# A change to a kernel

A Trainium2 kernel in raw Bass. Each change is traced through the code before it is run; then its result is given, and at the end why.

## The inputs

From the reference program:

~~~python
D_MODEL = 2048
BATCH = 1
SEQ = 512
DEPTH = 2
GRID_W = 64
HEAD_DIM = 128
A_HEADS = 8
A_KV_HEADS = 2
B_HEADS = 4
B_Q_LORA = 512
B_KV_LORA = 256
B_NOPE = 128
B_ROPE = 64
B_V = 128
C_HEADS = 4
WIN_ROWS = 8
WIN_COLS = 16
D_MIX = A_HEADS * HEAD_DIM + B_HEADS * B_V + C_HEADS * HEAD_DIM
Q_BLOCK = 128
ROPE_THETA = 10000.0
NORM_EPS = 1e-6
IN_SPLITS = (
    A_HEADS * HEAD_DIM,
    A_KV_HEADS * HEAD_DIM,
    A_KV_HEADS * HEAD_DIM,
    A_HEADS * HEAD_DIM,
    B_Q_LORA,
    B_KV_LORA,
    B_ROPE,
    B_HEADS * B_V,
    C_HEADS * HEAD_DIM,
    C_HEADS * HEAD_DIM,
    C_HEADS * HEAD_DIM,
    C_HEADS * HEAD_DIM,
)
D_IN = sum(IN_SPLITS)
D_MIX_2 = D_MODEL
EPS = 1e-6
SWA_HEAD_DIM = 64
SWA_HEADS = D_MIX_2 // 2 // SWA_HEAD_DIM
SWA_KV_HEADS = 4
SWA_GROUP = SWA_HEADS // SWA_KV_HEADS
SWA_WIDTH = SWA_HEADS * SWA_HEAD_DIM
SWA_KV_WIDTH = SWA_KV_HEADS * SWA_HEAD_DIM
WINDOW = 128
ROT_DIM = SWA_HEAD_DIM // 4
ROPE_THETA_2 = 500000.0
SG_GROUPS = 8
def setup_inputs(seed=0):
    out = dict(first_inputs(seed))
    for name, value in second_inputs(seed + 1).items():
        if name != "x":
            out[name + "_2"] = value
    return out
def setup_inputs(seed=0):
    import zlib
    import numpy as np
    out = dict(_drawn_inputs(seed))
    spreads = {}
    factors = {'b_mod_2': 4.894,
     'g_post_2': 4.7,
     'swa_sinks_2': 37.338,
     'sg_b_2': 4.845,
     'sg_ln_g_2': 8.0,
     'sg_ln_b_2': 47.18,
     'gla_b_gate_2': 6.691,
     'gla_norm_g_2': 5.774}
    for name, (base, spread) in spreads.items():
        noise = np.random.default_rng([zlib.crc32(name.encode()), seed]).standard_normal(out[name].shape)
        drawn = base * np.exp(spread * noise) if base else spread * noise
        out[name] = __import__('jax').numpy.asarray(drawn.astype(out[name].dtype))
    for name, factor in factors.items():
        out[name] = (out[name] * factor).astype(out[name].dtype)
    return out
~~~

## The kernel

This version passes the check below. Parts that the changes do not touch are left out, as marked.

~~~python
from contextlib import ExitStack
import numpy as np
import concourse.bass as bass
from concourse import mybir
F32 = mybir.dt.float32
F32R = mybir.dt.float32r
I32 = mybir.dt.int32
ALU = mybir.AluOpType
ACT = mybir.ActivationFunctionType
AX = mybir.AxisListType
P = 128
SEQ = 512
TT = SEQ // P
DM = 2048
KC = DM // P
PW = 512
ND = KC // 2
RS, RH = 2, 4
NIN, NOUT = 12, DM // PW
NP = NIN + NOUT
EPS = 1e-6
HD = 128
A_H, A_KV, B_H, C_H = 8, 2, 4, 4
B_Q, B_KV, B_NOPE, B_ROPE, B_V = 512, 256, 128, 64, 128
GRID_W = 64
DIN1 = 5952
# ... lines 27 to 33 stand in the diff
RPB_R, RPB_C = 15, 31
RPB_P = 2 * GRID_W - 1
GM = 14
# ... lines 37 to 41 left out
LEVELS = 6
# ... lines 43 to 45 left out
class Count:
    def __init__(self, sem, per, credit=0):
        self.sem, self.per, self.credit = sem, per, credit
        self.made = 0
    def at(self, blk, l, n):
        return l * self.per[blk] + (self.credit + n + (2 * self.per[0] if blk else 0))
    def next(self):
        self.made += 1
        return self.sem
    def now(self, blk, l):
        return self.at(blk, l, self.made)
# ... lines 57 to 97 left out
def build(nc, io, only_first=False):
    with ExitStack() as ctx:
# ... lines 100 to 104 left out
        def sb(name, shape, dt=F32, at=None):
            size = int(np.prod(shape[1:])) * 4
            offset = place[0] if at is None else at
# ... lines 108 to 117 left out
        Y = sb("Y", [P, TT, DM])
# ... lines 119 to 122 left out
        zone = sb("zone", [P, 14336])
        wmod = sb("wmod", [P, 2, PW])
        mprod = sb("mprod", [P, PW])
        macc = sb("macc", [P, PW])
# ... lines 127 to 129 left out
        rows = sb("rows", [P, P])
# ... lines 131 to 135 left out
        rs = sb("rs", [P, 64])
# ... lines 137 to 155 left out
        PP, ZQ, ZT, ZK, ZV = 0, 4096, 8192, 10240, 12288
        def view(first, *shape, of=zone):
            size = int(np.prod(shape))
            names = "abcd"[:len(shape)]
            v = of[:, first:first + size]
            if len(shape) == 1:
                return v
            return v.rearrange(f"p ({' '.join(names)}) -> p {' '.join(names)}",
                               **{n: s for n, s in zip(names, shape)})
        xs = view(0, TT, DM)
# ... lines 166 to 171 stand in the diff
        XP = bank[4:8]
        MSUM = bank[7]
        rpb_dram = nc.dram_tensor("rpb_pad", (2 * C_H * RPB_R, RPB_P), F32, kind="Internal").ap()
        g_dram = nc.dram_tensor("rpb_tiles", (2, P, C_H, GM, GRID_W), F32, kind="Internal").ap()
        mod_dram = nc.dram_tensor("mod_rows", (2, 3 * DM), F32, kind="Internal").ap()
        x_dram = io["out"].rearrange("o (t p) d -> p (o t) d", p=P)
# ... lines 178 to 180 left out
        def count(name, per1, per2=None, credit=0):
            return Count(sem(name), (per1, per1 if per2 is None else per2), credit)
        boot_dma = sem("boot_dma")
        boot_rpb = sem("boot_rpb")
        boot_x = sem("boot_x")
        boot_pool = sem("boot_pool")
# ... lines 187 to 189 left out
        boot_g = sem("boot_g")
# ... lines 191 to 194 left out
        lin_done = count("lin_done", NP * TT, credit=1)
        lin_free = [count(f"lin_free{t}", NP, credit=1) for t in range(TT)]
# ... lines 197 to 204 left out
        exp_done = count("exp_done", UNITS, credit=2)
        turn_done = count("turn_done", UNITS, credit=4)
        pt_done = count("pt_done", UNITS, credit=2)
        pv_done = count("pv_done", UNITS, credit=4)
# ... lines 209 to 223 stand in the diff
        sink_in = count("sink_in", 0, 16)
        sg_in = count("sg_in", 0, 16 * 6)
# ... lines 226 to 236 left out
        gm_done = count("gm_done", 0, 28)
        ga_done = count("ga_done", 0, 24)
# ... lines 239 to 246 stand in the diff
        mod_sum = count("mod_sum", NIN, 0, credit=1)
        mod_ev = count("mod_ev", NIN, 0, credit=1)
        mod_row = count("mod_row", 16 * NIN, 0, credit=1)
        dve_link = count("dve_link", DVE_LINKS1, DVE_LINKS2)
        aside = {}
        def apart(eng):
            if eng not in aside:
                aside[eng] = sem(f"aside{len(aside)}")
            eng.sem_inc(aside[eng], 1)
# ... lines 256 to 288 left out
        def turn_job(srcs, width, dst, scale=1.0):
            return ("turn", srcs, width, dst, scale)
        def mm_job(groups, n, dst, scale=1.0):
# ... lines 292 to 361 left out
        def _(sp):
            def double(blk, l, p, j, w, col, width=PW):
                sp.wait_ge(lo_done.sem, lo_done.at(blk, l, p * ND + j + 1 - RS))
                apart(sp)
                src = w[bass.ds(l, 1), 2 * j * P:(2 * j + 2) * P, bass.ds(col, width)]
                sp.dma_start(stage[:, j % RS, :, 0:width], src.rearrange("o (a p) n -> p (o a) n", p=P))\
                  .then_inc(w_landed[j % RS].sem, 16)
            def mod_double(l, p, j):
                for k in (2 * j, 2 * j + 1):
                    sp.wait_ge(mod_used.sem, mod_used.at(0, l, p * KC + k + 1 - 2))
                    apart(sp)
                    src = io["w_mod_2"][bass.ds(l, 1), k * P:(k + 1) * P, bass.ds(p * PW, PW)]
                    sp.dma_start(wmod[:, k % 2, :], src.rearrange("o p n -> (o p) n"))\
                      .then_inc(mod_landed[k % 2].sem, 16)
            def in_panel(l, p, col, width=PW):
# ... lines 377 to 409 stand in the diff
                  .then_inc(small_in.sem, 16)
                sp.dma_start(rows[KC:KC + 4, :], io["b_q_norm"][bass.ds(l, 1), :].rearrange("o (k p) -> (o k) p", p=P))\
                  .then_inc(small_in.sem, 16)
                sp.dma_start(rows[KC + 4:KC + 6, :], io["b_kv_norm"][bass.ds(l, 1), :].rearrange("o (k p) -> (o k) p", p=P))\
                  .then_inc(small_in.sem, 16)
# ... lines 415 to 420 stand in the diff
                    in_panel(l, p, C_Q0 + p * PW)
                in_panel(l, 4, 0)
                sp.wait_ge(fin_done.sem, fin_done.at(0, l, 16))
                apart(sp)
                sp.dma_start(view(PP + 3072, 2 * TT * HD), io["rope_a"].rearrange("p a t d -> p (a t d)"))\
                  .then_inc(a_in.sem, 16)
                for n, name in enumerate(("a_q_norm", "a_k_norm")):
                    src = io[name][bass.ds(l, 1), :]
                    sp.dma_start(view(PP + 2560 + n * HD, HD), src.broadcast_to([P, HD])).then_inc(a_in.sem, 16)
# ... lines 430 to 434 left out
                sp.dma_start(view(PP, 4, 768), io["b_w_uq"][bass.ds(l, 1)].rearrange("o (k p) n -> p (o k) n", p=P))\
                  .then_inc(b_in.sem, 16)
                sp.dma_start(view(ZK, 2, 1024), io["b_w_ukv"][bass.ds(l, 1)].rearrange("o (k p) n -> p (o k) n", p=P))\
                  .then_inc(b_in.sem, 16)
                sp.dma_start(view(PP + 3072, 2 * TT * B_ROPE), io["rope_b"].rearrange("p a t d -> p (a t d)"))\
# ... lines 440 to 459 stand in the diff
            apart(sp)
# ... lines 461 to 464 left out
            sp.dma_start(freq[:, :], io["freq"].rearrange("(o f) -> o f", o=1).broadcast_to([P, ROT // 2]))\
              .then_inc(boot2_dma, 16)
# ... lines 467 to 474 stand in the diff
                apart(sp)
                rows_in(0, io["g_pre_2"][one, :])
                rows_in(16, mod_dram[one, 0:DM])
                rows_in(32, mod_dram[one, DM:2 * DM])
                rows_in(48, io["b_mod_2"][one, 0:DM])
                rows_in(64, io["b_mod_2"][one, DM:2 * DM])
                sp.dma_start(rows[80:80 + SG_G, :], io["sg_b_2"][one].rearrange("o g t -> (o g) t")).then_inc(small_in.sem, 16)
# ... lines 482 to 494 left out
                sp.dma_start(sg_wt, io["sg_w_2"][one].rearrange("o g t s -> t (o g) s")).then_inc(sg_in.sem, 16)
                spread(ln_g, io["sg_ln_g_2"][one, :], sg_in)
                spread(ln_b, io["sg_ln_b_2"][one, :], sg_in)
                sp.dma_start(gate_w[0:G_RANK, :], io["gla_w_gate_up_2"][one].rearrange("o r n -> (o r) n")).then_inc(sg_in.sem, 16)
                spread(gate_b, io["gla_b_gate_2"][one, :], sg_in)
                spread(gla_g, io["gla_norm_g_2"][one, :], sg_in)
                with sp.Fori(8, 11) as p:
                    for j in range(ND):
                        double(1, l, p, j, io["w_in_2"], (p - 7) * PW + SU0)
                for j in range(ND):
                    double(1, l, 11, j, io["w_in_2"], CG0, G_RANK)
                sp.wait_ge(prep.sem, prep.at(1, l, SG_READY + 1))
# ... lines 507 to 531 stand in the diff
            def panel(blk, l, p, width=PW, src=None, n0=0):
                if src is not None:
                    for k in range(4):
                        turns(blk, l, n0, k, src)
                for j in range(ND):
                    pe.wait_ge(lo_done.sem, lo_done.at(blk, l, p * ND + j + 1))
                    for a in range(2):
# ... lines 539 to 544 left out
                        for t in range(TT):
                            if k == 0:
                                pe.wait_ge(lin_free[t].sem, lin_free[t].at(blk, l, p))
# ... lines 548 to 561 left out
            def job(blk, l, n, jb):
                kind, parts, width, dst, scale = jb
# ... lines 564 to 608 left out
                pe.wait_ge(fin_done.sem, fin_done.at(blk, l, br["first"] + n))
# ... lines 610 to 691 left out
            def level_turns(l, g, level, t):
# ... lines 693 to 697 left out
                for w in range(2):
                    for hp in range(2):
                        src = qk_g[:, t, w, tok(hp)] if level == LEVELS else qke[:, s % 2, t % 2, w, tok(hp)]
# ... lines 701 to 817 left out
        def _(act):
# ... lines 819 to 840 left out
            def take_copy(dst, width=PW, blk=0):
                def go(l, p):
                    for t in (0, 2):
                        act.wait_ge(lin_done.sem, lin_done.at(blk, l, p * TT + t + 1))
                        act.activation(dst(t, p), LIN[t][:, 0:width], ACT.Copy).then_inc(lin_free[t].sem, 1)
                return go
            def take_tanh(blk=0):
                def go(l, p):
                    for t in range(TT):
                        act.wait_ge(lin_done.sem, lin_done.at(blk, l, p * TT + t + 1))
                        if t >= 2:
                            act.wait_ge(lin_free[t - 2].sem, lin_free[t - 2].at(blk, l, p + 1))
# ... lines 853 to 855 left out
            def mod_row_out(l, p):
# ... lines 857 to 860 left out
                act.dma_start(mod_dram[bass.ds(l, 1), bass.ds(p * PW, PW)], mrow[:, :]).then_inc(mod_row.sem, 16)
            def in_panel(l, p, take, **kw):
                panel(0, l, p, take, **kw)
                mod_row_out(l, p)
# ... lines 865 to 870 stand in the diff
                def go(k):
                    act.wait_ge(xp_done.sem, xp_done.at(blk, l, n0 + k + 1))
# ... lines 873 to 875 left out
            def turned_mod(l):
                def go(k):
                    act.wait_ge(xp_done.sem, xp_done.at(1, l, k + 1))
                    act.wait_ge(xp_free.sem, xp_free.at(1, l, k + 1 - 2))
                    act.activation(turn_tmp[:, k % 2, :], XP[k % 4][:, :], ACT.Identity, scale=cols[:, k:k + 1],
                                   bias=cols[:, KC + k:KC + k + 1]).then_inc(xp_hi.sem, 1)
# ... lines 882 to 900 left out
            def attention(blk, l, br):
                n = 4 * br["heads"]
                for i in range(n + 2):
                    if i < n:
                        exp(blk, l, br, i)
                    if i >= 2:
# ... lines 907 to 916 stand in the diff
            act.sem_inc(ajob_ev.sem, ajob_ev.credit)
            act.sem_inc(mod_row.sem, mod_row.credit)
# ... lines 919 to 930 stand in the diff
                in_panel(l, 2, take_copy(lambda t, p: v_c[:, t, :]))
                in_panel(l, 3, take_tanh())
                attention(0, l, BR_C)
                with act.Fori(4, 6) as p:
                    in_panel(l, p, take_copy(lambda t, p: zone[:, bass.ds(ZQ + t * 1024 + (p - 4) * PW, PW)]))
# ... lines 936 to 951 left out
            def gelu_between(l):
                def go(j):
# ... lines 954 to 956 left out
                    if j == 2:
                        for t in range(TT):
                            act.wait_ge(lin_free[t].sem, lin_free[t].at(1, l, 9))
                    act.wait_ge(gelu_dve.sem, gelu_dve.at(1, l, j - 2))
                    if j % 2 == 0:
                        act.activation(gelu_tmp, x.rearrange("p t n -> p (t n)"), ACT.Square).then_inc(gelu_act.sem, 1)
# ... lines 963 to 965 left out
            def take_decays(l, n, dst):
                act.wait_ge(ajob_done.sem, ajob_done.at(1, l, n + 1))
                act.activation(dst, OUTB[n % 2][:, 0:512], ACT.Exp).then_inc(ajob_ev.sem, 1)
            def gla(l):
# ... lines 970 to 973 left out
                for n in range(4):
                    if n >= 2:
                        act.wait_ge(prep.sem, prep.at(1, l, QC_READY + n + 1 - 2))
# ... lines 977 to 984 left out
                for g in range(4 * (LEVELS + 1)):
# ... lines 986 to 991 left out
                    k = pr * LEVELS + level + 2
# ... lines 993 to 1001 stand in the diff
                panel(1, l, 2, take_copy(lambda t, p: kv_s[:, t, :], blk=1))
                with act.Fori(3, 7) as p:
# ... lines 1004 to 1008 left out
                panel(1, l, 9, take_copy(lambda t, p: view(ZV, TT, PW)[:, t, :], blk=1), between=gelu_between(l))
# ... lines 1010 to 1012 left out
                out_panel(1, l, NIN, True, turned=turned_hi(1, l, KC, 0.5))
# ... lines 1014 to 1019 stand in the diff
                c = p * ND + j
                dve.wait_ge(hi_done.sem, hi_done.at(blk, l, c + 1))
                used, n = ring_free(p, j)
                dve.wait_ge(used.sem, used.at(blk, l, n))
                dve.tensor_tensor(wlo[:, j % RH, :, 0:width], stage[:, j % RS, :, 0:width],
                                  whi[:, j % RH, :, 0:width].bitcast(F32), ALU.subtract).then_inc(lo_done.sem, 1)
# ... lines 1026 to 1041 left out
            def take_copy(dst, width=PW, blk=0):
                def go(l, p):
                    for t in (1, 3):
                        dve.wait_ge(lin_done.sem, lin_done.at(blk, l, p * TT + t + 1))
                        dve.tensor_copy(dst(t, p), LIN[t][:, 0:width]).then_inc(lin_free[t].sem, 1)
                return go
            def take_gate(ycol, n, blk=0):
                def go(l, p):
                    for t in range(TT):
                        dve.wait_ge(tanh_done.sem, tanh_done.at(blk, l, n(p) * TT + t + 1))
                        dve.scalar_tensor_tensor(out=Y[:, t, bass.ds(ycol(p), PW)], in0=tanh_tmp[:, t % 2, :], scalar=1.0,
                                                 in1=LIN[t][:, :], op0=ALU.add, op1=ALU.mult)\
                           .then_inc(lin_free[t].sem, 1)
                return go
            def rsqrt(blk, l, n, width):
                v, y, a = (nv[:, i, 0:n] for i in range(3))
                dve.wait_ge(dve_link.sem, dve_link.now(blk, l))
                dve.tensor_scalar(v, ss[:, 0:n], 1.0 / width, EPS, ALU.mult, ALU.add).then_inc(dve_link.next(), 1)
# ... lines 1060 to 1078 left out
            def turned_lo(blk, l, n0, scale):
                def go(k):
                    dve.wait_ge(xp_hi.sem, xp_hi.at(blk, l, n0 + k + 1))
                    s = scale if isinstance(scale, float) else scale[:, k:k + 1]
                    dve.scalar_tensor_tensor(out=act_lo[:, k, :], in0=XP[k % 4][:, :], scalar=s,
                                             in1=act_hi[:, k, :].bitcast(F32), op0=ALU.mult, op1=ALU.subtract)\
                       .then_inc(xp_free.sem, 1)
                return go
# ... lines 1087 to 1094 left out
            def take_job(blk, l, n, jb):
                kind, parts, width, dst, scale = jb
                dve.wait_ge(job_done.sem, job_done.at(blk, l, n + 1))
                if kind == "turn":
                    src = JOB[n % 2][0:width, 0:sum(s.shape[0] for s in parts)]
                else:
                    src = JOB[n % 2][:, 0:width]
# ... lines 1102 to 1105 left out
            def row_max(blk, l, br, i):
# ... lines 1107 to 1110 left out
                if br["name"] == "C":
                    bias = g_c[:, h, 6 - 2 * t:14 - 2 * t, :].rearrange("p m k -> p (m k)")
                    apart(dve)
                    dve.tensor_tensor_reduce(s, s, bias, 1.0, -3.0e38, ALU.add, ALU.max, m).then_inc(dve_link.next(), 1)
# ... lines 1115 to 1120 left out
                elif br["name"] == "S":
                    w = P * len(tiles_of(br, i))
                    apart(dve)
                    dve.tensor_tensor_reduce(s[:, 0:w], s[:, 0:w], band[:, 2 * P - w:2 * P], 1.0, sinks[:, h:h + 1],
                                             ALU.add, ALU.max, m).then_inc(dve_link.next(), 1)
# ... lines 1126 to 1129 left out
            def finish(blk, l, br, i):
# ... lines 1131 to 1134 left out
                if br["name"] == "S":
                    total = den[:, u % 4:u % 4 + 1]
                    dve.tensor_tensor(total, sm[:, u % 4:u % 4 + 1], es[:, u % 4:u % 4 + 1], ALU.add).then_inc(dve_link.next(), 1)
# ... lines 1138 to 1151 left out
                        finish(blk, l, br, i - 3)
            def out_panel(blk, l, p, after, between=None, turned=None):
# ... lines 1154 to 1172 stand in the diff
                    dve.tensor_tensor(t2.rearrange("p h (a s f) -> p h a s f", a=2, s=2)[:, :, :, s, :],
                                      x.rearrange("p h (a s f) -> p h a s f", a=2, s=2)[:, :, :, 1 - s, :],
                                      sin.rearrange("p h (a s f) -> p h a s f", a=2, s=2)[:, :, :, s, :], ALU.mult).then_inc(dve_link.next(), 1)
                dve.wait_ge(dve_link.sem, dve_link.now(blk, l))
                return dve.tensor_tensor(x, t1, t2, ALU.add)
# ... lines 1178 to 1181 left out
            def a_sums(l, t):
                nh = A_H + A_KV
                sq = view(PP, nh, HD)
                if t == 0:
                    for i in range(TT):
                        dve.wait_ge(lin_free[i].sem, lin_free[i].at(0, l, 7))
# ... lines 1188 to 1192 left out
                dve.tensor_reduce(ss[:, t * nh:(t + 1) * nh], sq, AX.X, ALU.add).then_inc(dve_link.next(), 1)
            def a_rope(l, t):
# ... lines 1195 to 1205 left out
                for x, n, o in ((q, A_H, 0), (k, A_KV, A_H * HD)):
                    done = rope(0, l, x, view(PP + o, n, HD), view(PP + 1280 + o, n, HD),
                                over(rope_a[:, 0, t, :], n), over(rope_a[:, 1, t, :], n), 32)
                    if t == TT - 1 and n == A_KV:
                        done.then_inc(prep.sem, 1)
# ... lines 1211 to 1229 left out
            def b_between(l):
                junk = view(ZT + 1024, PW)
                def go(j):
                    if j == 2:
                        for t in range(TT):
                            dve.wait_ge(lin_free[t].sem, lin_free[t].at(0, l, 11))
                        for t in range(TT):
                            for x, o in ((cq_b[:, t, :], 0), (ckv_b[:, t, 0:B_KV], TT)):
                                dve.tensor_tensor_reduce(junk[:, 0:x.shape[-1]], x, x, float(B_Q // x.shape[-1]), 0.0,
                                                         ALU.mult, ALU.add, ss[:, o + t:o + t + 1]).then_inc(dve_link.next(), 1)
# ... lines 1240 to 1242 left out
                    elif j == 4:
                        for t in range(TT):
                            dve.tensor_scalar(cq_b[:, t, :], cq_b[:, t, :], rs[:, t:t + 1], None, ALU.mult).then_inc(dve_link.next(), 1)
                            dve.tensor_scalar(ckv_b[:, t, 0:B_KV], ckv_b[:, t, 0:B_KV], rs[:, TT + t:TT + t + 1], None,
                                              ALU.mult).then_inc(dve_link.next(), 1)
                    elif j == 5:
                        dve.wait_ge(b_in.sem, b_in.at(0, l, 48))
                        dve.wait_ge(dve_link.sem, dve_link.now(0, l))
                        rope(0, l, ckv_b[:, :, B_KV:B_CKV_W], view(PP + 3584, TT, B_ROPE), view(PP + 3840, TT, B_ROPE),
                             cos_b, sin_b, 16).then_inc(prep.sem, 1)
                return go
            dve.sem_inc(lo_done.sem, lo_done.credit)
            for c in lin_free:
                dve.sem_inc(c.sem, c.credit)
            for c in (xp_free, job_ev, fin_done, prep):
                dve.sem_inc(c.sem, c.credit)
            dve.wait_ge(boot_act, 1)
            dve.scalar_tensor_tensor(out=csil[:, :], in0=ctmp[:, :], scalar=1.0, in1=JOB[0][:, 0:KC],
# ... lines 1261 to 1274 stand in the diff
                        dve.wait_ge(g_in.sem, g_in.at(0, l, 16))
                        g = view(ZQ, C_H * GM, GRID_W)
                        dve.tensor_tensor(g, g, over(gmask[:, :], C_H * GM), ALU.add).then_inc(dve_link.next(), 1)
# ... lines 1278 to 1284 stand in the diff
                dve.wait_ge(dve_link.sem, dve_link.now(0, l))
                attention(0, l, BR_C)
                with dve.Fori(4, 6) as p:
                    panel(0, l, p, take_copy(lambda t, p: zone[:, bass.ds(ZQ + t * 1024 + (p - 4) * PW, PW)]))
# ... lines 1289 to 1306 left out
                for t in range(TT):
# ... lines 1308 to 1311 left out
                    if t == TT - 1:
                        done.then_inc(prep.sem, 1)
                    else:
                        done.then_inc(dve_link.next(), 1)
                dve.wait_ge(dve_link.sem, dve_link.now(0, l))
                for jb in JOBS_B3:
# ... lines 1318 to 1324 stand in the diff
                residual(0, l)
                assert dve_link.made == DVE_LINKS1, dve_link.made
# ... lines 1327 to 1347 left out
            def swa_rope(l):
                for t in range(TT):
                    dve.wait_ge(lin_free[t].sem, lin_free[t].at(1, l, 3))
# ... lines 1351 to 1415 left out
            def spatial(l):
# ... lines 1417 to 1422 left out
                for n in range(4):
                    dve.wait_ge(job_done.sem, job_done.at(1, l, 23 + n + 1))
                    for i in range(2):
                        g = 2 * n + i
                        tmp = view(PP + (n % 2) * PW + i * 256, TT, SG_C)
                        src = JOB[(23 + n) % 2][:, i * 256:(i + 1) * 256].rearrange("p (t c) -> p t c", t=TT)
# ... lines 1429 to 1440 left out
            def gla(l):
# ... lines 1442 to 1497 left out
                for g in range(4 * (LEVELS + 1)):
# ... lines 1499 to 1505 left out
                    for e in range(2):
                        dst = sacc[:, t, e, :] if level == 0 else stmp[:, g % 2, e, :]
# ... lines 1508 to 1514 left out
                for t in range(TT):
# ... lines 1516 to 1530 left out
                    dve.tensor_reduce(ss[:, t * G_H:(t + 1) * G_H], osq, AX.X, ALU.add).then_inc(dve_link.next(), 1)
# ... lines 1532 to 1539 left out
                for t in range(TT):
                    y = Y[:, t, Y_C:DM].rearrange("p (h v) -> p h v", h=G_H)
                    if t == TT - 1:
                        dve.wait_ge(dve_link.sem, dve_link.now(1, l))
                        dve.tensor_tensor(y, y, og[:, t, :, :], ALU.mult).then_inc(prep.sem, 1)
                    else:
# ... lines 1546 to 1553 stand in the diff
                dve.tensor_tensor(cols[:, 32:48], cols[:, 32:48], cols[:, 64:80], ALU.add).then_inc(dve_link.next(), 1)
                dve.tensor_tensor(cols[:, 16:32], cols[:, 16:32], cols[:, 48:64], ALU.add).then_inc(dve_link.next(), 1)
                dve.tensor_scalar(bias_c[:, :], cols[:, 80:88], 0.5, None, ALU.mult).then_inc(dve_link.next(), 1)
                dve.wait_ge(dve_link.sem, dve_link.now(1, l))
# ... lines 1558 to 1567 stand in the diff
                j0 = BR_S["j0"]
                dve.wait_ge(sink_in.sem, sink_in.at(1, l, 16))
# ... lines 1570 to 1577 left out
                panel(1, l, 9, take_copy(lambda t, p: view(ZV, TT, PW)[:, t, :], blk=1), between=gelu_between(l))
                panel(1, l, 10, take_copy(lambda t, p: vv_g[:, t, :], blk=1), next_width=G_RANK, between=norm_between(l))
                panel(1, l, 11, take_copy(lambda t, p: cg[:, t, :], G_RANK, blk=1), width=G_RANK)
                for t in range(TT):
                    dve.wait_ge(lin_free[t].sem, lin_free[t].at(1, l, NIN))
# ... lines 1583 to 1595 stand in the diff
        @block.gpsimd
        def _(pool):
# ... lines 1598 to 1604 stand in the diff
            pool.wait_ge(boot_dve, 2)
            def mod_panel(l, p):
                for k in range(KC):
                    m = p * KC + k
                    pool.wait_ge(mod_landed[k % 2].sem, mod_landed[k % 2].at(0, l, 16 * (p * (KC // 2) + k // 2 + 1)))
# ... lines 1610 to 1615 left out
                    apart(pool)
                    if k == 0:
                        pool.tensor_copy(macc[:, :], mprod[:, :]).then_inc(mod_added.sem, 1)
                    else:
                        pool.tensor_tensor(macc[:, :], macc[:, :], mprod[:, :], ALU.add).then_inc(mod_added.sem, 1)
                    pool.wait_ge(mod_added.sem, mod_added.at(0, l, m + 1))
            with pool.Fori(0, 2) as l:
                with pool.Fori(0, NIN) as p:
                    mod_panel(l, p)
            with pool.Fori(0, 2) as l:
                for g in range(4 * (LEVELS + 1)):
                    pr, level, i = g // (2 * LEVELS + 2), g // 2 % (LEVELS + 1), g % 2
# ... lines 1628 to 1634 left out
                    pool.tensor_tensor(acc, acc, stmp[:, g % 2, :, :], ALU.add).then_inc(ga_done.sem, 1)
# ... lines 1636 to 1639 left out
def kernel(**inputs):
# ... lines 1641 to 1648 left out
    io = {name: nc.dram_tensor(f"in_{name}", a.shape, mybir.dt.from_np(a.dtype), kind="ExternalInput").ap()
          for name, a in arrays.items()}
    io["out"] = nc.dram_tensor("out_0", (1, SEQ, DM), F32, kind="ExternalOutput").ap()
# ... lines 1652 to 1654 left out
~~~

## The check

Each version is built for the chip and then run in the instruction-level simulator with its race detector on. The run must end, and the outputs must be finite and agree with the reference within bounds. A version can fail by a data race, a semaphore race, a deadlock, NaN or inf, wrong values, a read of memory that it has not written, or a refusal by the build. The simulator fills memory that was never written with NaN and refuses most reads of bytes that still belong to an earlier tile.

## Change 1, to the kernel above

~~~diff
--- before.py
+++ after.py
@@ -27,7 +27,7 @@
 A_Q0, B_CQ0, B_CKV0, B_G0, C_Q0 = 0, 2560, 3072, 3392, 3904
 B_CKV_W = B_KV + B_ROPE
 LEAD = 2
-DVE_LINKS1, DVE_LINKS2 = 256, 383
+DVE_LINKS1, DVE_LINKS2 = 252, 380
 SC_A, SC_B, SC_C = HD ** -0.5, (B_NOPE + B_ROPE) ** -0.5, HD ** -0.5
 Y_B, Y_C = 1024, 1536
 UNITS = 64
@@ -166,6 +166,7 @@
         probs = view(PP, 4, SEQ)
         probsT = view(PP + 2048, 4, SEQ)
         tanh_tmp = view(ZT, 2, PW)
+        rpb_pad = view(ZV, RPB_P)
         bank = [ctx.enter_context(nc.psum_tensor(f"bank{i}", [P, 512], F32)) for i in range(8)]
         LIN, JOB, OUTB, SCORE, TURN = bank[0:4], bank[0:2], bank[2:4], bank[4:6], bank[6:8]
         PAST = [bank[0:2], bank[6:8]]
@@ -209,15 +210,15 @@
         fin_done = count("fin_done", UNITS, credit=2)
         sq_done = count("sq_done", TT + TT * NOUT, TT + TT * NOUT)
         tanh_done = count("tanh_done", 16, 16)
-        prep = count("prep", 11, 15, credit=TT)
+        prep = count("prep", 11, 14, credit=TT)
         XS_READY, A_READY, BTM_READY, QPE_READY = 0, 4, 5, 6
         XNEW = 7
         small_in = count("small_in", 16 * 3, 16 * 6)
         a_in = count("a_in", 16 * 3, 0)
         b_in = count("b_in", 16 * 3, 0)
         g_in = count("g_in", 16, 0)
-        S_READY, SG_READY, LA_READY, QC_READY, Y_READY, GB_READY = 4, 5, 6, 7, 9, 10
-        XNEW2 = 11
+        S_READY, SG_READY, LA_READY, QC_READY, Y_READY = 4, 5, 6, 7, 9
+        XNEW2 = 10
         boot2_dma = sem("boot2_dma")
         boot2_act = sem("boot2_act")
         boot2_dve = sem("boot2_dve")
@@ -239,8 +240,9 @@
         go_done = count("go_done", 0, TT)
         go_free = count("go_free", 0, TT)
         go_copied = count("go_copied", 0, TT)
-        end_in = count("end_in", 16 * 2, 16 * 4)
-        x_saved = count("x_saved", 16 * TT, credit=1)
+        end_in = count("end_in", 16, 16)
+        gain_in = count("gain_in", 16, 16 * 3)
+        x_saved = count("x_saved", 16 * TT)
         mod_landed = [count(f"mod_landed{s}", 16 * NIN * KC // 2, 0) for s in range(2)]
         mod_used = count("mod_used", NIN * KC, 0, credit=2)
         mod_added = count("mod_added", NIN * KC, 0)
@@ -377,33 +379,15 @@
                 for j in range(ND):
                     double(0, l, p, j, io["w_in"], col, width)
                     mod_double(l, p, j)
-            def out_panel(blk, l, p, w):
-                for j in range(ND):
+            def out_panel(blk, l, p, w, first=0, last=ND):
+                for j in range(first, last):
                     double(blk, l, p, j, w, (p - NIN) * PW)
-            sp.sem_inc(x_saved.sem, x_saved.credit)
+            def spread(dst, src, landed):
+                sp.dma_start(dst, src.broadcast_to([P, src.shape[-1]])).then_inc(landed.sem, 16)
+            sp.dma_start(rows[0:KC, :], io["c_2"].rearrange("o (k p) -> (o k) p", p=P)).then_inc(boot_dma, 16)
             for t in range(TT):
                 sp.dma_start(Y[:, t, :], x_in[:, t, :]).then_inc(boot_x, 16)
-            sp.dma_start(rows[0:KC, :], io["c_2"].rearrange("o (k p) -> (o k) p", p=P)).then_inc(boot_dma, 16)
             sp.dma_start(gmask[:, :], io["near_mask"]).then_inc(boot_dma, 16)
-            sp.wait_ge(boot_pool, 6)
-            pad = view(0, RPB_P)
-            sp.dma_start(pad[0:2 * C_H * RPB_R, 48:48 + RPB_C],
-                         io["c_rpb"].rearrange("l h r c -> (l h r) c")).then_inc(boot_rpb, 16)
-            sp.wait_ge(boot_rpb, 16)
-            sp.dma_start(rpb_dram, pad[0:2 * C_H * RPB_R, :]).then_inc(boot_rpb, 16)
-            sp.wait_ge(boot_x, 16 * TT)
-            for t in range(TT):
-                sp.dma_start(x_dram[:, t, :], Y[:, t, :]).then_inc(boot_x, 16)
-            sp.wait_ge(boot_rpb, 32)
-            for l in range(2):
-                for h in range(C_H):
-                    for rr in range(2):
-                        src = bass.AP(tensor=rpb_dram.tensor,
-                                      offset=((l * C_H + h) * RPB_R + 1 - rr) * RPB_P + GRID_W - 1,
-                                      ap=[[RPB_P, GM], [-1, GRID_W], [1, GRID_W]])
-                        sp.dma_start(g_dram[l, rr * GRID_W:(rr + 1) * GRID_W, h].rearrange("c m k -> m c k"), src).then_inc(boot_g, 16)
-            sp.wait_ge(boot_g, 16 * 16)
-            sp.wait_ge(boot_x, 32 * TT)
             sp.wait_ge(boot_pe, 1)
             with sp.Fori(0, 2) as l:
                 sp.dma_start(rows[0:KC, :], io["norm_pre"][bass.ds(l, 1), :].rearrange("o (k p) -> (o k) p", p=P))\
@@ -415,6 +399,7 @@
                 in_panel(l, 0, C_Q0)
                 sp.wait_ge(xp_done.sem, xp_done.at(0, l, KC))
                 apart(sp)
+                sp.wait_ge(boot_g, 16 * 16)
                 sp.dma_start(view(ZQ, C_H * GM * GRID_W),
                              g_dram[bass.ds(l, 1)].rearrange("o p h m k -> (o p) (h m k)")).then_inc(g_in.sem, 16)
                 with sp.Fori(1, 4) as p:
@@ -440,20 +425,16 @@
                   .then_inc(b_in.sem, 16)
                 in_panel(l, 10, B_CKV0, B_CKV_W)
                 in_panel(l, 11, B_G0)
-                out_panel(0, l, NIN, io["w_out"])
+                out_panel(0, l, NIN, io["w_out"], 0, LEAD)
                 sp.wait_ge(fin_done.sem, fin_done.at(0, l, UNITS))
                 apart(sp)
-                sp.wait_ge(x_saved.sem, x_saved.at(0, l, 0))
+                spread(view(ZT, DM), io["norm_post"][bass.ds(l, 1), :], gain_in)
+                out_panel(0, l, NIN, io["w_out"], LEAD)
+                sp.wait_ge(x_saved.sem, x_saved.at(0, l, 16 * TT))
                 apart(sp)
                 sp.dma_start(xs, x_dram).then_inc(end_in.sem, 16)
-                src = io["norm_post"][bass.ds(l, 1), :]
-                sp.dma_start(view(ZT, DM), src.broadcast_to([P, DM])).then_inc(end_in.sem, 16)
                 with sp.Fori(NIN + 1, NP) as p:
                     out_panel(0, l, p, io["w_out"])
-                for t in range(TT):
-                    sp.wait_ge(prep.sem, prep.at(0, l, XNEW + t + 1))
-                    apart(sp)
-                    sp.dma_start(x_dram[:, t, :], Y[:, t, :]).then_inc(x_saved.sem, 16)
             sp.wait_ge(mod_row.sem, mod_row.at(0, 2, 0))
             apart(sp)
             sp.wait_ge(mod_added.sem, mod_added.at(0, 2, 0))
@@ -467,8 +448,6 @@
             def rows_in(first, src):
                 n = src.shape[-1] // P
                 sp.dma_start(rows[first:first + n, :], src.rearrange("o (k p) -> (o k) p", p=P)).then_inc(small_in.sem, 16)
-            def spread(dst, src, landed):
-                sp.dma_start(dst, src.broadcast_to([P, src.shape[-1]])).then_inc(landed.sem, 16)
             with sp.Fori(0, 2) as l:
                 one = bass.ds(l, 1)
                 sp.wait_ge(job_ev.sem, job_ev.at(1, l, 0))
@@ -507,25 +486,19 @@
                 apart(sp)
                 sp.dma_start(gsum, io["gla_sums"]).then_inc(gla_in.sem, 16)
                 sp.dma_start(gmasks, io["gla_masks"]).then_inc(gla_in.sem, 16)
-                out_panel(1, l, NIN, io["w_out_2"])
+                out_panel(1, l, NIN, io["w_out_2"], 0, LEAD)
                 sp.wait_ge(prep.sem, prep.at(1, l, Y_READY + 1))
                 apart(sp)
-                sp.wait_ge(x_saved.sem, x_saved.at(1, l, 0))
+                spread(view(ZT, DM), mod_dram[one, 2 * DM:3 * DM], gain_in)
+                spread(view(ZV, DM), io["b_mod_2"][one, 2 * DM:3 * DM], gain_in)
+                spread(view(ZK, DM), io["g_post_2"][one, :], gain_in)
+                out_panel(1, l, NIN, io["w_out_2"], LEAD)
+                sp.wait_ge(x_saved.sem, x_saved.at(1, l, 16 * TT))
                 apart(sp)
                 sp.dma_start(xs, x_dram).then_inc(end_in.sem, 16)
-                spread(view(ZT, DM), mod_dram[one, 2 * DM:3 * DM], end_in)
-                spread(view(ZV, DM), io["b_mod_2"][one, 2 * DM:3 * DM], end_in)
-                out_panel(1, l, NIN + 1, io["w_out_2"])
-                sp.wait_ge(prep.sem, prep.at(1, l, GB_READY + 1))
-                apart(sp)
-                spread(view(ZV, DM), io["g_post_2"][one, :], end_in)
-                with sp.Fori(NIN + 2, NP) as p:
+                with sp.Fori(NIN + 1, NP) as p:
                     out_panel(1, l, p, io["w_out_2"])
-                for t in range(TT):
-                    sp.wait_ge(prep.sem, prep.at(1, l, XNEW2 + t + 1))
-                    apart(sp)
-                    sp.dma_start(x_dram[:, t, :], Y[:, t, :]).then_inc(x_saved.sem, 16)
-            sp.wait_ge(x_saved.sem, x_saved.at(1, 2, 0))
+            sp.wait_ge(x_saved.sem, x_saved.at(1, 2, 16 * TT))
             apart(sp)
         @block.tensor
         def _(pe):
@@ -865,6 +838,7 @@
             def square_sums(blk, l):
                 for t in range(TT):
                     act.wait_ge(prep.sem, prep.at(blk, l, t + 1 - TT))
+                    act.dma_start(x_dram[:, t, :], Y[:, t, :]).then_inc(x_saved.sem, 16)
                     act.activation(xs[:, t, :], Y[:, t, :], ACT.Square, accum_out=ss[:, t:t + 1])\
                        .then_inc(sq_done.sem, 1)
             def turned_hi(blk, l, n0, scale):
@@ -907,10 +881,10 @@
                         take_turn(blk, l, br, i - 2)
             def out_panel(blk, l, p, after, turned=None):
                 panel(blk, l, p, None, after=after, turned=turned)
-                act.wait_ge(sq_done.sem, sq_done.at(blk, l, TT + (p - NIN) * TT))
-                for t in range(TT):
+                for t in range(TT):
+                    act.wait_ge(sq_done.sem, sq_done.at(blk, l, TT + (p - NIN) * TT + t - 1))
                     act.wait_ge(lin_done.sem, lin_done.at(blk, l, p * TT + t + 1))
-                    act.activation(view(ZK + t * PW, PW), LIN[t][:, :], ACT.Square,
+                    act.activation((mprod, macc)[t % 2][:, :], LIN[t][:, :], ACT.Square,
                                    accum_out=ss[:, bass.ds(TT + t * NOUT + p - NIN, 1)]).then_inc(sq_done.sem, 1)
             act.sem_inc(exp_done.sem, exp_done.credit)
             act.sem_inc(mod_ev.sem, mod_ev.credit)
@@ -919,12 +893,25 @@
             act.sem_inc(pt_done.sem, pt_done.credit)
             act.wait_ge(boot_pe, 1)
             act.activation(ctmp[:, :], JOB[0][:, 0:KC], ACT.Tanh, scale=0.5).then_inc(boot_act, 1)
-            act.wait_ge(boot_x, 16 * 2 * TT)
+            act.wait_ge(boot_pool, 6)
+            act.dma_start(rpb_pad[0:2 * C_H * RPB_R, 48:48 + RPB_C],
+                          io["c_rpb"].rearrange("l h r c -> (l h r) c")).then_inc(boot_rpb, 16)
+            act.wait_ge(boot_rpb, 16)
+            act.dma_start(rpb_dram, rpb_pad[0:2 * C_H * RPB_R, :]).then_inc(boot_rpb, 16)
             act.wait_ge(boot_rpb, 32)
+            for l in range(2):
+                for h in range(C_H):
+                    for rr in range(2):
+                        src = bass.AP(tensor=rpb_dram.tensor,
+                                      offset=((l * C_H + h) * RPB_R + 1 - rr) * RPB_P + GRID_W - 1,
+                                      ap=[[RPB_P, GM], [-1, GRID_W], [1, GRID_W]])
+                        act.dma_start(g_dram[l, rr * GRID_W:(rr + 1) * GRID_W, h].rearrange("c m k -> m c k"), src)\
+                           .then_inc(boot_g, 16)
+            act.wait_ge(boot_x, 16 * TT)
             with act.Fori(0, 2) as l:
+                square_sums(0, l)
                 for j in range(LEAD):
                     split_hi(0, l, 0, j)
-                square_sums(0, l)
                 act.wait_ge(job_ev.sem, job_ev.at(0, l, 1))
                 in_panel(l, 0, take_copy(lambda t, p: view(0, TT, PW)[:, t, :]), turned=turned_hi(0, l, 0, cols))
                 in_panel(l, 1, take_copy(lambda t, p: view(2048, TT, PW)[:, t, :]))
@@ -993,9 +980,9 @@
                     if i == 1 and level < LEVELS and k < 2 * LEVELS:
                         level_decays(k)
             with act.Fori(0, 2) as l:
+                square_sums(1, l)
                 for j in range(LEAD):
                     split_hi(1, l, 0, j)
-                square_sums(1, l)
                 act.wait_ge(prep.sem, prep.at(1, l, XS_READY + 1))
                 panel(1, l, 0, take_copy(lambda t, p: q_s[:, t, 0:PW], blk=1), turned=turned_mod(l))
                 panel(1, l, 1, take_copy(lambda t, p: q_s[:, t, PW:2 * PW], blk=1))
@@ -1014,6 +1001,9 @@
                 with act.Fori(NIN + 1, NP - 1) as p:
                     out_panel(1, l, p, True)
                 out_panel(1, l, NP - 1, False)
+            for t in range(TT):
+                act.wait_ge(prep.sem, prep.at(1, 2, t + 1 - TT))
+                act.dma_start(x_dram[:, t, :], Y[:, t, :]).then_inc(x_saved.sem, 16)
         @block.vector
         def _(dve):
             def split_lo(blk, l, p, j, width=PW):
@@ -1154,19 +1144,15 @@
                 panel(blk, l, p, None, after=after, between=between, turned=turned)
                 for t in range(TT):
                     dve.wait_ge(sq_done.sem, sq_done.at(blk, l, TT + (p - NIN) * TT + t + 1))
-                    dve.tensor_copy(Y[:, t, bass.ds((p - NIN) * PW, PW)], LIN[t][:, :]).then_inc(lin_free[t].sem, 1)
+                    dve.tensor_tensor(Y[:, t, bass.ds((p - NIN) * PW, PW)], LIN[t][:, :],
+                                      zone[:, bass.ds(ZT + (p - NIN) * PW, PW)], ALU.mult).then_inc(lin_free[t].sem, 1)
             def residual(blk, l):
                 dve.tensor_reduce(ss[:, 0:TT], ss[:, TT:TT + TT * NOUT].rearrange("p (t q) -> p t q", t=TT), AX.X, ALU.add).then_inc(dve_link.next(), 1)
                 rsqrt(blk, l, TT, DM)
-                dve.wait_ge(end_in.sem, end_in.at(blk, l, 64 if blk else 32))
-                if blk:
-                    dve.tensor_tensor(view(ZT, DM), view(ZT, DM), view(ZV, DM), ALU.mult).then_inc(dve_link.next(), 1)
-                    dve.wait_ge(dve_link.sem, dve_link.now(blk, l))
-                for t in range(TT):
-                    dve.scalar_tensor_tensor(out=Y[:, t, :], in0=Y[:, t, :], scalar=rs[:, t:t + 1], in1=view(ZT, DM),
-                                             op0=ALU.mult, op1=ALU.mult).then_inc(dve_link.next(), 1)
-                    dve.wait_ge(dve_link.sem, dve_link.now(blk, l))
-                    dve.tensor_tensor(Y[:, t, :], Y[:, t, :], xs[:, t, :], ALU.add).then_inc(prep.sem, 1)
+                dve.wait_ge(end_in.sem, end_in.at(blk, l, 16))
+                for t in range(TT):
+                    dve.scalar_tensor_tensor(out=Y[:, t, :], in0=Y[:, t, :], scalar=rs[:, t:t + 1], in1=xs[:, t, :],
+                                             op0=ALU.mult, op1=ALU.add).then_inc(prep.sem, 1)
             def rope(blk, l, x, t1, t2, cos, sin, half):
                 dve.tensor_tensor(t1, x, cos, ALU.mult).then_inc(dve_link.next(), 1)
                 for s in range(2):
@@ -1261,14 +1247,13 @@
                                      op0=ALU.add, op1=ALU.mult).then_inc(boot_dve, 1)
             dve.wait_ge(boot_dve, 1)
             dve.tensor_scalar(csil[:, :], csil[:, :], 0.5, None, ALU.mult).then_inc(boot_dve, 1)
-            dve.wait_ge(boot_g, 256)
             with dve.Fori(0, 2) as l:
                 dve_link.made = 0
-                for j in range(LEAD):
-                    split_lo(0, l, 0, j)
                 dve.wait_ge(job_done.sem, job_done.at(0, l, 1))
                 dve.tensor_copy(cols[:, 0:KC + 6], JOB[0][:, 0:KC + 6]).then_inc(job_ev.sem, 1)
                 normalise(0, l)
+                for j in range(LEAD):
+                    split_lo(0, l, 0, j)
                 dve.wait_ge(job_ev.sem, job_ev.at(0, l, 1))
                 def mask_bias(j):
                     if j == 4:
@@ -1278,7 +1263,7 @@
                 panel(0, l, 0, take_copy(lambda t, p: view(0, TT, PW)[:, t, :]), turned=turned_lo(0, l, 0, cols))
                 panel(0, l, 1, take_copy(lambda t, p: view(2048, TT, PW)[:, t, :]))
                 panel(0, l, 2, take_copy(lambda t, p: v_c[:, t, :]), between=mask_bias)
-                dve.wait_ge(x_saved.sem, x_saved.at(0, l, 0))
+                dve.wait_ge(x_saved.sem, x_saved.at(0, l, 16 * TT))
                 panel(0, l, 3, take_gate(lambda p: Y_C, lambda p: 0))
                 for n, jb in enumerate(JOBS_C):
                     take_job(0, l, BR_C["j0"] + n, jb)
@@ -1318,7 +1303,10 @@
                     take_job(0, l, n, jb)
                     n += 1
                 attention(0, l, BR_B)
-                out_panel(0, l, NIN, True, turned=turned_lo(0, l, KC, 0.5))
+                def gain_landed(j):
+                    if j == ND - 1:
+                        dve.wait_ge(gain_in.sem, gain_in.at(0, l, 16))
+                out_panel(0, l, NIN, True, gain_landed, turned=turned_lo(0, l, KC, 0.5))
                 with dve.Fori(NIN + 1, NP - 1) as p:
                     out_panel(0, l, p, True)
                 out_panel(0, l, NP - 1, False)
@@ -1546,8 +1534,6 @@
                         dve.tensor_tensor(y, y, og[:, t, :, :], ALU.mult).then_inc(dve_link.next(), 1)
             with dve.Fori(0, 2) as l:
                 dve_link.made = 0
-                for j in range(LEAD):
-                    split_lo(1, l, 0, j)
                 dve.wait_ge(job_done.sem, job_done.at(1, l, 1))
                 dve.tensor_copy(cols[:, 0:88], JOB[0][:, 0:88]).then_inc(job_ev.sem, 1)
                 dve.wait_ge(job_ev.sem, job_ev.at(1, l, 1))
@@ -1558,10 +1544,12 @@
                 dve.scalar_tensor_tensor(out=cols[:, 0:16], in0=cols[:, 32:48], scalar=1.0, in1=cols[:, 0:16],
                                          op0=ALU.add, op1=ALU.mult).then_inc(dve_link.next(), 1)
                 normalise(1, l)
+                for j in range(LEAD):
+                    split_lo(1, l, 0, j)
                 panel(1, l, 0, take_copy(lambda t, p: q_s[:, t, 0:PW], blk=1), turned=turned_mod(l))
                 panel(1, l, 1, take_copy(lambda t, p: q_s[:, t, PW:2 * PW], blk=1))
                 panel(1, l, 2, take_copy(lambda t, p: kv_s[:, t, :], blk=1))
-                dve.wait_ge(x_saved.sem, x_saved.at(1, l, 0))
+                dve.wait_ge(x_saved.sem, x_saved.at(1, l, 16 * TT))
                 panel(1, l, 3, take_gate(lambda p: 0, lambda p: 0, 1), between=lambda j: swa_rope(l) if j == 4 else None)
                 with dve.Fori(4, 7) as p:
                     panel(1, l, p, take_gate(lambda p: (p - 3) * PW, lambda p: p - 3, 1))
@@ -1583,13 +1571,17 @@
                 dve.wait_ge(gla_in.sem, gla_in.at(1, l, 32))
                 spatial(l)
                 gla(l)
-                out_panel(1, l, NIN, True, turned=turned_lo(1, l, KC, 0.5))
-                def gate_bias(j):
-                    if j == 6:
-                        dve.wait_ge(end_in.sem, end_in.at(1, l, 48))
-                        dve.tensor_tensor(view(ZT, DM), view(ZT, DM), view(ZV, DM), ALU.add).then_inc(prep.sem, 1)
-                out_panel(1, l, NIN + 1, True, gate_bias)
-                out_panel(1, l, NIN + 2, True)
+                def gains(j):
+                    if j == ND - 1:
+                        g = view(ZT, DM)
+                        dve.wait_ge(gain_in.sem, gain_in.at(1, l, 48))
+                        dve.tensor_tensor(g, g, view(ZV, DM), ALU.add).then_inc(dve_link.next(), 1)
+                        dve.wait_ge(dve_link.sem, dve_link.now(1, l))
+                        dve.tensor_tensor(g, g, view(ZK, DM), ALU.mult).then_inc(dve_link.next(), 1)
+                        dve.wait_ge(dve_link.sem, dve_link.now(1, l))
+                out_panel(1, l, NIN, True, gains, turned=turned_lo(1, l, KC, 0.5))
+                with dve.Fori(NIN + 1, NP - 1) as p:
+                    out_panel(1, l, p, True)
                 out_panel(1, l, NP - 1, False)
                 residual(1, l)
                 assert dve_link.made == DVE_LINKS2, dve_link.made
@@ -1598,7 +1590,7 @@
             pool.sem_inc(mod_used.sem, mod_used.credit)
             pool.memset(ident[:, :], 0.0).then_inc(boot_pool, 1)
             pool.memset(ones[:, :], 1.0).then_inc(boot_pool, 1)
-            pool.memset(view(0, RPB_P + 1), 0.0).then_inc(boot_pool, 4)
+            pool.memset(view(ZV, RPB_P + 1), 0.0).then_inc(boot_pool, 4)
             pool.wait_ge(boot_pool, 6)
             pool.affine_select(out=ident[:, :], in_=ident[:, :], compare_op=ALU.not_equal, fill=1.0,
                                base=0, pattern=[[-1, P]], channel_multiplier=1).then_inc(boot_pool, 1)
~~~

### Trace

1. The hunks in order.
- Link totals become 252 and 380.
- `rpb_pad` is added at ZV (zone 12288).
- `prep` per layer in block 2 goes 15 to 14; GB_READY goes and XNEW2 becomes 10.
- `end_in` is 16 per layer, `gain_in` is new, and `x_saved` loses its credit.
- SP boot loses the bias-table and x-copy work; `spread` moves up.
- SP gains a `boot_g` wait before the `g_dram` load.
- SP block 1 and block 2 ends: gains are loaded early into ZT, ZV and ZK, `xs` waits `x_saved`, and the waits on XNEW with the `x_dram` stores go.
- ACT `square_sums` issues the stores of Y.
- ACT `out_panel` writes its square junk into `mprod` and `macc` instead of ZK.
- ACT boot takes the bias-table DMAs; `square_sums` precedes `split_hi`; final stores are added.
- DVE: gain multiply at evacuation, shorter `residual`, `split_lo` after `normalise`, new `x_saved` values, `gain_landed` and `gains`.
- Pool memsets ZV.

2. Link totals. Block 1 `residual` loses four `scalar_tensor_tensor` increments on `dve_link`; 256 - 4 = 252. Block 2 loses those four and the ZT by ZV multiply, and `gains` adds two: 383 - 5 + 2 = 380. Both agree with the constants.

3. `prep`. In block 2 the increment in `gate_bias` goes, so 14 per layer. `Y_READY + 1` = 10, and the four residual increments are 11 to 14. `square_sums(1, l)` waits `at(1, l, t+1-4)`: for l=0 that is 22+4+t-3 = 23+t, which is credit 4, two block 1 layers of 11 each less 4, plus the four residual increments counted up to t. For l=1 it is 37+t, the same distance from 14 more. The last, `at(1, 2, ...)`, is 51+t. The total is 4+22+28 = 54, reached at t=3.

4. `x_saved`. Each `square_sums` adds 4*16 = 64. The waits are 64 and 128 in block 1, 192 and 256 in block 2. The final stores make 320, and `at(1, 2, 64)` = 128+128+64 = 320. Could increments of a later layer meet an earlier wait? Each later batch follows `prep`, which follows `end_in`, which follows SP's `x_saved` wait; DVE waits too, before `take_gate`. No mixing arises, and every wait asks for the whole batch, as the Trainium skill's DMA page requires of shared counts.

5. Does a store still read Y while Y is rewritten? The first write of Y in a layer is `take_gate`, in panel 3, after `dve.wait_ge(x_saved.sem, x_saved.at(0, l, 16 * TT))`; block 2 has the same line. Reading `x_dram` into `xs` also follows that count. At boot, `act.wait_ge(boot_x, 16 * TT)` precedes the first store. Closed.

6. Boot table. Pool memsets 128 words at ZV, raising `boot_pool` by 4; ACT waits `boot_pool` at 6, fills columns 48 to 78, waits 16, stores, waits 32, then issues the 16 strided copies. SP waits `boot_g` 256 before reading `g_dram`. ACT and SP issues are both allowed. DVE's dropped wait on 256 is covered through `g_in`.

7. Order of splits. SP brings two doubles before it needs `lo_done`; ACT and DVE reach `split_hi` and `split_lo` after squares and `normalise`, which need Y, rows and `prep` only. SP's rows load precedes its panel loads. No cycle shows. In block 1's first out panel, SP supplies j=0 and 1, waits `fin_done` at UNITS, then goes on; the visible lookahead is LEAD = 2, which is what was supplied.

8. Gains. Block 1: DVE at j=7 of panel 12 waits `gain_in` 16, then the takes read ZT columns `(p - NIN) * PW`. The squares are of raw LIN; Y holds LIN times gain; `residual` does Y * rs + xs. The norm times gain plus x is preserved. Block 2: three loads, 48, then (ZT+ZV)*ZK, each link awaited. ACT's squares no longer write ZK, so they do not strike the g_post load. One PSUM and one SBUF input per evacuation is legal.

9. Square junk within ACT. At p=12, t=0 waits `sq_done` 3, t=1 waits 4, t=2 waits 5, t=3 waits 6 past the layer base. t=2 rewrites `mprod` after t=0's square, which is count 5. The reuse on ACT is ordered.

10. Who else writes `mprod` and `macc`? Pool's `mod_panel` does: `pool.tensor_copy(macc[:, :], mprod[:, :])` at k=0 and the adds after it, in both layers of block 1. Is pool of the same layer finished when ACT squares panel 12? ACT's `in_panel` runs `mod_row_out(l, p)` for each panel through 11, so the sum of panel 11 seems to come first; its wait is left out, but the name fits. This direction looks covered.

11. The other direction: is pool of layer 1 held until ACT's squares of panel 15 in layer 0 are done? Pool waits `mod_landed[0].at(0, 1, 16)`, the load of `wmod` slot 0 for l=1. SP issues that load in `in_panel(1, 0, C_Q0)` after `double(0, 1, 0, 0)`, whose wait is `lo_done.at(0, 1, 0*ND + 0 + 1 - RS)`, count -1 of layer 1: one short of the layer 0 total of 16*8 = 128, so split 127 (panel 15, j=6). `mod_used.at(0, 1, -1)` needs all but one pool use of layer 0, long since made by panel 11.

12. What precedes split 127 on DVE? It is made inside panel 15, before PE can finish that panel: `pe.wait_ge(lo_done.sem, lo_done.at(blk, l, p * ND + j + 1))` needs split 128 at j=7. ACT's squares of panel 15 wait `lin_done` for `p * TT + t + 1`, hence after split 128. So SP may load `wmod` for layer 1 before any of those four squares, and the loading order never passes through `sq_done`.

13. Did an earlier line hold SP back? The removed block `sp.wait_ge(prep.sem, prep.at(0, l, XNEW + t + 1))` did: those `prep` increments followed `residual`, which followed all squares. After the change the last SP lines of the layer are `out_panel(0, l, p, io["w_out"])`, with only `lo_done` waits, then rows loads with none. Pool's other waits in the hidden lines 1610 to 1615 are not printed; in the version before, ACT had no access to these buffers, so the printed code gives no reason for a wait on `sq_done` there, and the diff adds none.

14. Collision: ACT at l=0, p=15 writes `mprod` (t=0, 2) and `macc` (t=1, 3), while pool at l=1, p=0, k=0 writes `mprod` and then `macc`. These are different engines, and the Trainium skill's overview says engines are ordered only by semaphores. A square landing after pool's product would also spoil the modulation sum, but the detector meets the unordered writes first.

15. Block 2 squares: SP waits `mod_added.at(0, 2, 0)` before block 2, so pool's modulation use is over. Whether `stmp` shares these bytes is left out.

16. Forecast. Counts, gains, stores and boot order hold. The fault met first is the unordered pair on `mprod` and `macc` at the boundary between layer 0 and layer 1 of block 1, opened by moving the junk and dropping SP's `prep` waits. A data race is expected; wrong values would come only after it.

Verdict before the run: it fails with a data race (chance of passing: 8 in 100).

### Result

The version failed with a data race.

~~~text
RaceCondition: Single-core race (core 0)
WRITE(mprod_58) without proper synchronization with prior op READ(mprod_58) which is Pool instruction #414, but this WRITE is only synchronized with Pool instructions through #405.
Prior Instruction I-19842 :  PL TensorTensor out=[dt.float32@macc_59_set:[[512, 128], [1, 512]]] in=[dt.float32@macc_59_set:[[512, 128], [1, 512]], dt.float32@mprod_58_set:[[512, 128], [1, 512]]] op=AluOpType.add  update:S[mod_added]++1
Current Instruction I-11568 : ACT Activation wait:S[lin_done]>=R[Activation_tmp_11192] out=[dt.float32@mprod_58_set:[[512, 128], [1, 512]], dt.float32@ss_68_set+7:[[64, 128], [1, 1]]] in=[dt.float32@bank0_set:[[512, 128], [1, 512]], 0, 1, 0] func=ActivationFunctionType.Square  update:S[sq_done]++1
~~~

## Trying a fix

Steps 11 to 14 found this fault: `ss` column 7 is t=0 of panel 15, and Pool #414, reading `mprod_58`, lies beyond ACT's knowledge through #405. The junk needs bytes Pool never uses; `XP` banks 4 and 5 stand idle here, whereas `ZK` holds block 2's gain.

~~~diff
--- before.py
+++ after.py
@@ -885,5 +885,5 @@
                     act.wait_ge(sq_done.sem, sq_done.at(blk, l, TT + (p - NIN) * TT + t - 1))
                     act.wait_ge(lin_done.sem, lin_done.at(blk, l, p * TT + t + 1))
-                    act.activation((mprod, macc)[t % 2][:, :], LIN[t][:, :], ACT.Square,
+                    act.activation(XP[t % 2][:, :], LIN[t][:, :], ACT.Square,
                                    accum_out=ss[:, bass.ds(TT + t * NOUT + p - NIN, 1)]).then_inc(sq_done.sem, 1)
             act.sem_inc(exp_done.sem, exp_done.credit)
~~~

Pool cannot touch PSUM, so its pair with ACT vanishes. `lin_done` of panel 12 likely follows every read of `XP`, since the matmuls need `act_lo`; the next turns follow `residual`, hence `sq_done`. The old `sq_done` waits still order reuse by t, and no count changes. The risk is a left-out TensorE use of banks 4 or 5 at a layer boundary, or another fault hidden behind this one. Chance of passing: 66 in 100.

The patched version passed the check.

The run confirms that the squares in `XP[t % 2]` meet neither Pool nor a pending use of banks 4 and 5; the patched version was not run on a chip. It cures the fault by separating the bytes and gives up only the junk's place. "The junk needs bytes Pool never uses" is too strong: SP could instead wait for layer 0's full `sq_done` before the next `mod_double` (not run). Safety of `XP` was guessed from left-out waits.

## Why change 1 failed

The rule, from the skill's overview: engines are ordered only by semaphores. Before the change the squares went to ZK, and SP's loop on `prep.at(0, l, XNEW + t + 1)` held the next layer's loads until `residual`, after every square.

The result on silicon could be wrong: a square written to `macc` after Pool has begun layer 1's sum destroys that modulation row (not run).

The trace in hindsight. Steps 10 to 14 decided it, and the cause is the reported one. One clause of step 12 is false: the loading order does pass through `sq_done` for panels 12 to 14, since DVE waits those squares before it makes split 127 inside panel 15; only panel 15's four squares are left unordered, and the report names the first of them. The last clause of step 14 is false too: the detector did not report two unordered writes, but ACT's write against a read of `mprod` by one of Pool's adds, which run only at k of 1 or more. Recounted: links 252 and 380; `prep` 23+t, 37+t, 51+t, total 54; `x_saved` 320; `sq_done` waits 3 to 6 past the base; split 127 of 128. The message settles step 13's doubt about lines 1610 to 1615: nothing there orders Pool against that square. Step 10 rested on the unseen wait of `mod_row_out`, and Pool's write of `mprod` itself stands in left-out lines. Step 15 left `stmp` open, and the patched version does not answer it, because its squares no longer touch `mprod` or `macc`. The trace named no second fault. The patched version supports the closed counts and boot order in the simulator only.

To carry over. When scratch output moves into another engine's buffer, whether or not the same change drops waits, check both directions: a chain of semaphore waits must lead from that engine's last use to the new writer, and from the new writer's completion to that engine's next use, across the loop boundary too.
